# A change to a kernel

A Trainium2 kernel in raw Bass. Each change is traced through the code before it is run; then its result is given, and at the end why.

## The inputs

From the reference program:

~~~python
D_MODEL = 1024
BATCH = 1
SEQ = 256
DEPTH = 1
D_CONV = 512
CONV_GROUPS = 8
CONV_WIDTH = 3
HG_HEADS = 4
HG_KD = 128
HG_VD = 128
D_HG = HG_HEADS * HG_KD
D_MIX = D_CONV + D_HG
D_IN = 3 * D_CONV + 4 * D_HG
CHUNK = 32
PEER_HEADS = 8
N_KEYS = 128
N_EXPERTS = N_KEYS * N_KEYS
D_QUERY = 256
HALF_Q = D_QUERY // 2
PEER_TOPK = 16
TOKEN_BLOCK = 128
EPS = 1e-6
N_META = 16
GRID_W = 64
NA_WIN_ROWS = 8
NA_WIN_COLS = 16
NA_HEADS = 8
NA_HEAD_DIM = 64
NA_WIDTH = NA_HEADS * NA_HEAD_DIM
GLA_HEADS = 4
GLA_DK = 64
GLA_DV = 128
GLA_KW = GLA_HEADS * GLA_DK
GLA_VW = GLA_HEADS * GLA_DV
GLA_GATE_RANK = 16
GLA_GATE_TAU = 16.0
GLA_CHUNK = 64
MIX_WIDTH = NA_WIDTH + GLA_VW
IN_COLS = 3 * NA_WIDTH + 2 * GLA_KW + 2 * GLA_VW + 2 * GLA_GATE_RANK
D_FF = 2816
CONV_W = 3
RMS_EPS = 1e-6
_drawn_inputs = setup_inputs
def setup_inputs(seed=0):
    out = dict(first_inputs(seed))
    for name, value in second_inputs(seed + 1).items():
        if name != "x":
            out[name + "_2"] = value
    return out
def setup_inputs(seed=0):
    import zlib
    import numpy as np
    out = dict(_drawn_inputs(seed))
    spreads = {}
    factors = {'hg_lb_logits': 3.21, 'ffn_conv_b_2': 3.546}
    for name, (base, spread) in spreads.items():
        noise = np.random.default_rng([zlib.crc32(name.encode()), seed]).standard_normal(out[name].shape)
        drawn = base * np.exp(spread * noise) if base else spread * noise
        out[name] = __import__('jax').numpy.asarray(drawn.astype(out[name].dtype))
    for name, factor in factors.items():
        out[name] = (out[name] * factor).astype(out[name].dtype)
    return out
~~~

## The kernel

This version passes the check below. Parts that the changes do not touch are left out, as marked.

~~~python
import itertools
from contextlib import ExitStack
import numpy as np
import concourse.bass as bass
from concourse import mybir
ALU = mybir.AluOpType
ACT = mybir.ActivationFunctionType
AX = mybir.AxisListType
F32 = mybir.dt.float32
F32R = mybir.dt.float32r
U32 = mybir.dt.uint32
P = 128
T = 256
# ... lines 14 to 17 left out
NEG = -3.0e38
HALVES = (0, 1)
# ... lines 20 to 34 left out
        self.at = {name: i + 1 for i, name in enumerate(names)}
# ... lines 36 to 38 left out
    def by(self, name):
        self.made += 1
        assert self.at[name] == self.made, (name, self.made)
        return self.sem, 1
# ... lines 43 to 47 left out
    def add(self, name, emptied, hold=False):
        while self.turn % 8 in self.held:
            self.turn += 1
        b = self.turn % 8
        self.turn += 1
        self.tiles[name] = (b, self.left[b])
        self.left[b] = emptied
        if hold:
            self.held.add(b)
# ... lines 57 to 64 left out
def repeat(ap, n, at=1):
# ... lines 66 to 73 left out
def build(nc, xT, metaT, vec, keysT, rpb, w_in, w_out, wq, u_tab, v_tab, w_in2, up_f, up_b, w_o2,
          w_ff1, w_ff2, out):
    ctx = ExitStack()
    with ctx:
# ... lines 78 to 81 left out
        one = sb("one", [P, P])
# ... lines 83 to 95 left out
        arena = deck.enter_context(nc.sbuf_tensor("arena", [P, LOW], F32))
# ... lines 97 to 107 left out
        bank = Psum(ps)
# ... lines 109 to 128 left out
        XG = eight(arena[:, 10880:12928])
# ... lines 130 to 132 left out
        CC, CB, Q, KH, GG, VN, SG, E1, E2, E3, KN, AT = (take(1024) for _ in range(12))
# ... lines 134 to 138 left out
        bi = bias.rearrange("p (g t) -> p g t", g=16)
        take = cutter(2176, LOW)
        QT = take(4096).rearrange("p (g t) -> p g t", g=16)
        H0 = arena[:, 4352:6528].rearrange("p (k t) -> p k t", k=8)
# ... lines 143 to 229 left out
        def slot(n):
            s = place_of(n)
            space = ring if s < 2 else high
            s %= 2
            return space[:, s * 4096:(s + 1) * 4096].rearrange("p (k n) -> p k n", k=NK)
        slot_sem = [ctx.enter_context(nc.semaphore(f"slot{i}")) for i in range(4)]
# ... lines 236 to 245 left out
        R4, R8 = range(4), range(8)
        l_x = [line(f"xin{i}") for i in R4]
        l_vec, l_key, l_up, l_bias, l_meta, l_out = (line(n) for n in ("vec", "key", "up", "rpb", "meta", "out"))
        FIRST_IN = (line("first"), 16)
        VEC_IN, KEY_IN, UP_IN, BIAS_IN, META_IN = (l_vec, 16), (l_key, 16), (l_up, 32), (l_bias, 512), (l_meta, 16)
        const = steps("const", ["eps", "one", "id0", "ident", "b0", "b1", "blk", "m0", "mask1", "io0", "iota",
                                "upz", "bias0", "z0"])
        later = steps("later", [("b", h, r, x) for h in HALVES for r in R4 for x in HALVES] +
# ... lines 254 to 272 left out
        w_hi, w_lo, w_used = (steps(n, list(range(36))) for n in ("w_hi", "w_lo", "w_used"))
        q_a = steps("q_act", [(x, j) for j in R4 for x in ("e", "q")] + ["ln", "exp"])
        f_a = steps("f_act", list(R4) + ["ln", "exp", "lnf", "dec", "e1", "e2", "e3"])
        hg_v = steps("hg_dve", ["q", "f0", "f1", "f2", "f3", "kh", "G", "e3", "qd", "kd", "ke", "sg"])
# ... lines 277 to 293 left out
        WQ = [(0, j, i) for i in HALVES for j in R4] + [(c, j) for c in (1, 2, 3) for j in R4]
        wq_t = steps("wq_pe", WQ)
        wq_a = steps("wq_act", WQ)
        sc_t = steps("score_pe", [(i, c) for c in R4 for i in HALVES])
        sc_a = steps("score_act", [(i, c) for c in R4 for i in HALVES])
# ... lines 299 to 401 left out
        for j in R4:
            bank.add(("q", j), q_a["q", j])
# ... lines 404 to 439 left out
        def weave(conv, rec):
            for n in range(12):
                if n == 2:
                    next(rec, None)
                next(conv, None)
                for _ in range(2 if n < 2 else 1):
                    next(rec, None)
# ... lines 447 to 457 left out
        for i in HALVES:
            for j in R4:
                bank.add(("wq", 0, j, i), wq_a[0, j, i])
            if i == 0:
                bank.add("n2", n2.rs["ln"])
            bank.add(("sc", i, 0), sc_a[i, 0])
# ... lines 464 to 476 stand in the diff
            yield
# ... lines 478 to 487 left out
        def picks(turn, join):
            first = join(0)
            for k in range(PICKS + LAG):
                turn(k)
                if k > 128 + LAG and k % 4 == 3:
                    next(first, None)
            for _ in first:
                pass
# ... lines 496 to 501 stand in the diff
                    bank.add(("pay", m // 128, half), jn_v[m // 128]["p%d" % half], hold=True)
            if m in (128, 255):
                for half in HALVES:
                    bank.release(("pay", m // 255, half))
        picks(plan_turn, plan_join)
        def plan_linear():
# ... lines 508 to 517 left out
            for x in ("gv", "gs"):
                for j in R4:
                    bank.add((x, j), lin_a[x, j])
                    next(gate, None)
# ... lines 522 to 571 left out
        def braid(near, lin):
            turn, alive = 0, 2
            while alive:
                alive = 0
                for q in (near, lin, lin) if turn >= 12 else (near, lin):
                    if next(q, 7) != 7:
# ... lines 578 to 588 left out
        for half in HALVES:
# ... lines 590 to 597 left out
        def fresh(e, name):
            if bank.before(name) is not None:
                e.wait_ge(*bank.before(name))
            return bank[name]
# ... lines 602 to 607 left out
        for n, (c, _, _, last) in enumerate(jobs2):
# ... lines 609 to 616 left out
        def pieces(n, jobs, wh, wl):
            c, nk, j, _ = jobs[n]
            if c == 2:
                hi, lo = (x[:, n % 4, :].rearrange("p (k n) -> p k n", n=512) for x in (wh, wl))
                return slot(c)[:, 2 * j:2 * j + 2, :], hi, lo
            hi, lo = (x[:, n % 4, 0:128 * nk].rearrange("p (k n) -> p k n", n=128) for x in (wh, wl))
            return slot(c)[:, 0:nk, 128 * j:128 * j + 128], hi, lo
        def split_high(e, n, jobs, wh, wl, made, used):
# ... lines 625 to 629 left out
            elif n == 1 or jobs[n - 1][0] != jobs[n][0]:
# ... lines 631 to 650 left out
        def fp32_tile(e, b, w, j, M, X, N, done):
            for k in R8:
                m = e.matmul(b[0:M, 0:N], w[:, k, 128 * j:128 * j + M], X[:, k, :], start=(k == 0), stop=(k == 7))
            m.then_inc(*done)
# ... lines 655 to 666 left out
        def inverse_root(e, norm, name, N, rs, width):
# ... lines 668 to 670 left out
            e.activation(rs, rs, ACT.Exp, scale=-0.5).then_inc(*norm.rs.by("exp"))
# ... lines 672 to 681 left out
        def _(e):
            xv = xT.rearrange("(k p) t -> p k t", p=P)
            e.dma_start(slot(0)[:, :, 0:128], cols(w_in, 1536, 1664)[0][1]).then_inc(FIRST_IN[0], 16)
            for i in R4:
                e.dma_start(XT[:, 2 * i:2 * i + 2, :], xv[:, 2 * i:2 * i + 2, :]).then_inc(l_x[i], 16)
            for n, pieces_ in enumerate(chunks):
                if slot_user[n] is not None:
                    e.wait_ge(*freed[slot_user[n]])
                if n in (10, 11):
                    e.wait_ge(*w_used[35])
                for off, src in pieces_:
                    k, m = src.shape[1], src.shape[2]
# ... lines 694 to 700 stand in the diff
                        for h in R8:
                            src = bass.AP(rpb.tensor, (h * 7 + 3 - r) * 64 * 31 + 15, [[30, 64], [64 * 31, 4], [1, 64]])
                            dst = bi[64 * half:64 * half + 64, 2 * h + i, 16:L].rearrange("p (a c) -> p a c", c=64)
# ... lines 704 to 711 left out
        def _(e):
            def tile1(t, name, ready=None):
                multiply(e, t, fresh(e, name), jobs1, WH1, WL1, w_lo, w_used, XH1, XL1, 0, 8, 8, T, ready)
            for j in R4:
                tile1(j, ("q", j), None if j else lambda k, x: front["xl", k] if x else xh[k])
                if j == 1:
# ... lines 718 to 720 left out
                    e.matmul(b[:, 0:T], one[:, :], SQ[:, 0, :], start=True, stop=True)
                    for i in HALVES:
                        m = e.matmul(b[:, T + i:T + i + 1], SQ[:, 0, 128 * i:128 * i + 128], one[:, 0:1], start=True, stop=True)
# ... lines 724 to 728 left out
            for j in R4:
# ... lines 730 to 737 left out
                m.then_inc(*w_used.by(8 + j))
            for j in R4:
                tile1(12 + j, ("g", j))
            def conv_norm(j):
                b = fresh(e, ("cn", j))
                e.wait_ge(*cn_a[j, "sq"])
                e.matmul(b[:, 0:T], blk[:, :], four(CC)[:, j, :], start=True, stop=True).then_inc(*cn_t.by(j))
# ... lines 745 to 751 left out
            def recurrence():
                e.wait_ge(*const["ident"])
                e.wait_ge(*hg_v["ke"])
# ... lines 755 to 797 left out
                for half in HALVES:
                    b = fresh(e, ("hsum", half))
                    e.wait_ge(*r_a["sq"])
                    e.matmul(b[:, :], one[:, :], E2[:, 512 * half:512 * half + 512], start=True,
                             stop=True).then_inc(*r_t.by(("sum", half)))
# ... lines 803 to 805 left out
            def x1_tile(j, ks):
# ... lines 807 to 809 left out
                for k in ks:
                    if j == 0:
                        e.wait_ge(*mh[k])
                    e.matmul(b[:, 0:T], hi[:, k, :], XH1[:, k, :], start=(k == 0), stop=False)
                    e.matmul(b[:, 0:T], lo[:, k, :], XH1[:, k, :], start=False, stop=False)
                    if j == 0:
                        e.wait_ge(*(ml[1] if k in ON_POOL else ml[0])[k])
                    m = e.matmul(b[:, 0:T], hi[:, k, :], XL1[:, k, :], start=False, stop=(k == 3))
                if ks[-1] == 3:
                    m.then_inc(*w_used.by(28 + j))
# ... lines 820 to 827 left out
            def scores(i, c):
                b = fresh(e, ("sc", i, c))
                for g in R4:
                    if c == 0:
                        e.wait_ge(*wq_a[0, g, i])
                    elif i == 0:
                        e.wait_ge(*wq_a[c, g])
                    m = e.matmul(b[:, 128 * g:128 * g + 128], QT[:, 4 * c + g, 128 * i:128 * i + 128],
                                 KEY[:, 4 * c + g, :], start=True, stop=True)
                m.then_inc(*sc_t.by((i, c)))
            def turned(c):
                for x in turns(c):
                    src, i, h = (XG if x[0] == "h2" else XT), x[1], x[2]
                    b = fresh(e, ("turn", x))
                    for k in R4:
                        m = flip128(e, b[:, 128 * k:128 * k + 128], src[:, 4 * h + k, 128 * i:128 * i + 128])
                    m.then_inc(*turn_t.by(x))
            e.wait_ge(*landed[9])
            for i in HALVES:
                tk = slice(128 * i, 128 * i + 128)
                for j in R4:
                    b = fresh(e, ("wq", 0, j, i))
                    for k in R8:
                        if i == 0 and j == 0:
                            e.wait_ge(*xg_a[k])
                        m = e.matmul(b[:, 0:128], slot(9)[:, k, 128 * j:128 * j + 128], XG[:, k, tk], start=(k == 0),
                                     stop=(k == 7))
                    m.then_inc(*wq_t.by((0, j, i)))
# ... lines 856 to 860 left out
                    m.then_inc(*n2.sum.by(0))
                    e.wait_ge(*KEY_IN)
# ... lines 863 to 875 stand in the diff
                yield
                yield
# ... lines 878 to 890 left out
                for q in R4:
                    if i == 0:
                        e.wait_ge(*landed[13 + q])
                    for j in R4:
                        fp32_tile(e, fresh(e, ("jp", i, ("j", q, j))), slot(13 + q), j, P, UT[:, :, c0:c1], c1 - c0,
# ... lines 896 to 901 stand in the diff
                i, col = m // 128, m % 128
                src, here = gathered("v", m)
# ... lines 904 to 906 left out
                for half in HALVES:
                    mm = e.matmul(pay[half][:, :], DG[PE_AT[m] % 4], src[:, 512 * half:512 * half + 512],
# ... lines 909 to 918 left out
            def linear():
                e.wait_ge(*landed[17])
                fp32_tile(e, fresh(e, "z"), slot(17), 0, 32, UT, L, lin_t.by("z"))
# ... lines 922 to 933 left out
                for c, x in enumerate(("gv", "gs")):
                    e.wait_ge(*landed[18 + c])
                    for j in R4:
                        fp32_tile(e, fresh(e, (x, j)), slot(18 + c), j, P, UT, L, lin_t.by((x, j)))
                        next(gate, None)
# ... lines 939 to 1000 left out
            def near():
# ... lines 1002 to 1023 left out
                e.wait_ge(*later["once"])
# ... lines 1025 to 1093 left out
            for half in HALVES:
                for c, (k0, k1) in enumerate(((0, 8), (8, 16), (16, 22))):
                    for j in R4:
                        z = 4 * half + j
                        b = fresh(e, ("z", z)) if c == 0 else bank["z", z]
                        tile2(t, b, YH, YL, k0, k1, 22, (lambda k, x: y_v["l", k] if x else y_a["h", k]) if not half and not j else None)
# ... lines 1100 to 1112 left out
        def _(e):
            def exp_and_log():
                e.preload_act_table_set("natural_log_exp_and_others")
            def copy(to, src, done, scale=1.0):
                e.activation(to, src, ACT.Copy, scale=scale).then_inc(*done)
            def squares(norm, k, to, src):
                e.activation(to[:, k, :], src, ACT.Square).then_inc(*norm.sq.by(k))
            def split1(n):
                split_high(e, n, jobs1, WH1, WL1, w_hi, w_used)
            def sigmoid(x, s):
                e.activation(x, x, ACT.Ln, bias=1.0).then_inc(*s.by("ln"))
                e.wait_ge(*s["ln"])
                e.activation(x, x, ACT.Exp, scale=-1.0).then_inc(*s.by("exp"))
            exp_and_log()
            e.dma_start(vecs[:, :], vec).then_inc(l_vec, 16)
            split1(0)
            e.wait_ge(*VEC_IN)
            for k in R8:
                e.wait_ge(l_x[k // 2], 16)
                copy(XH1[:, k, :], XT[:, k, :], xh.by(k), V("norm_mix", k))
            split1(1)
            for k in R8:
                squares(n1, k, SQ, XT[:, k, :])
            split1(2)
# ... lines 1137 to 1142 left out
            split1(3)
            e.wait_ge(*n1.sum[0])
            for x, a, b in (("", RS1, bank["n1"][:, 0:T]), ("col ", RC1, bank["n1"][:, T:T + 2])):
                e.activation(a, b, ACT.Ln, bias=eps[:, 0:1], scale=1.0 / D).then_inc(*n1.rs.by(x + "ln"))
# ... lines 1147 to 1169 stand in the diff
            split1(13)
            e.activation(E2, GG, ACT.Exp, scale=-1.0).then_inc(*f_a.by("e2"))
# ... lines 1172 to 1182 stand in the diff
                e.activation(four(E1)[:, j, :], bank["g", j][:, 0:T], ACT.Exp, scale=-1.0).then_inc(*g_a.by(("e", j)))
                copy(four(SG)[:, j, :], bank["g", j][:, 0:T], g_a.by(("g", j)))
            e.wait_ge(*g_a["e", 3])
            sigmoid(E1, g_a)
# ... lines 1187 to 1189 left out
            def cn_root(j):
                r_ = four(RS)[:, j, :]
                e.wait_ge(*cn_t[j])
                e.activation(r_, bank["cn", j][:, 0:T], ACT.Ln, bias=eps[:, 0:1],
                             scale=1.0 / 64).then_inc(*cn_a.by((j, "ln")))
                e.wait_ge(*cn_a[j, "ln"])
                e.activation(r_, r_, ACT.Exp, scale=-0.5).then_inc(*cn_a.by((j, "exp")))
            def mix_high(k):
                e.wait_ge(*(cn_v[k] if k < 4 else hg_out[k - 4]))
# ... lines 1199 to 1211 stand in the diff
                            e.wait_ge(*w_used[27])
                            for k in MORDER[:6]:
# ... lines 1214 to 1219 stand in the diff
                mix_high(3)
            def recurrence():
                for i in HALVES:
                    e.wait_ge(*r_t["kn", i])
                    copy(KN3[:, i, :], bank["kn", i][:, :], r_a.by(("kn", i)))
                    yield
                for i in HALVES:
                    e.wait_ge(*r_t["at", i])
                    copy(AT3[:, i, :, :], four(bank["at", i][:, :]), r_a.by(("at", i)))
# ... lines 1229 to 1232 left out
                for i in HALVES:
                    copy(OT[:, :, 128 * i:128 * i + 128], four(bank["o", i][:, :]), r_a.by(("ot", i)))
# ... lines 1235 to 1237 left out
                for half in HALVES:
                    e.wait_ge(*r_t["sum", half])
                    if half == 0:
                        e.wait_ge(*hg_v["sg"])
                    e.activation(E1[:, 512 * half:512 * half + 512], bank["hsum", half][:, :], ACT.Ln, bias=eps[:, 0:1],
                                 scale=1.0 / 128).then_inc(*r_a.by(("ln", half)))
                e.wait_ge(*r_a["ln", 1])
# ... lines 1245 to 1251 stand in the diff
                copy(XG[:, k, :], XT[:, k, :], xg_a.by(k), V("norm_ffn", k))
                squares(n2, k, SQ, XT[:, k, :])
            def score(i, c):
                e.wait_ge(*sc_t[i, c])
                copy(SC[i][:, 512 * c:512 * c + 512], bank["sc", i, c][:, :], sc_a.by((i, c)), RC2[:, i:i + 1])
            def turned(c):
                for x in turns(c):
                    dst, i, h = (H2N if x[0] == "h2" else X1N)[x[1]], x[1], x[2]
                    e.wait_ge(*turn_t[x])
                    copy(dst[:, 512 * h:512 * h + 512], bank["turn", x][:, :], turn_a.by(x),
                         RC2[:, i:i + 1] if x[0] == "h2" else 1.0)
            for i in HALVES:
                tk = slice(128 * i, 128 * i + 128)
                for j in R4:
                    e.wait_ge(*wq_t[0, j, i])
                    copy(QT[:, j, tk], bank["wq", 0, j, i][:, 0:128], wq_a.by((0, j, i)))
                if i == 0:
# ... lines 1269 to 1271 left out
                    e.activation(RC2, RC2, ACT.Exp, scale=-0.5).then_inc(*n2.rs.by("exp"))
                    e.wait_ge(*n2.rs["exp"])
# ... lines 1274 to 1287 stand in the diff
                ss = SM[:, 16 + i:17 + i]
                yield
# ... lines 1290 to 1294 left out
                e.activation(ss, ss, ACT.Exp, scale=-0.5).then_inc(*a.by("exp"))
# ... lines 1296 to 1302 left out
                for k in R8:
                    e.wait_ge(*v["t", k])
                    squares(njs[i], k, sq, H0[:, k, c0:c1])
# ... lines 1306 to 1308 left out
                for q, (dst, sc) in enumerate(((NQ, (0.125,) * 4), (NKT, (1.0,) * 4), (NV, (1.0,) * 4),
                                               (GQK, (0.125, 0.125, 1.0, 1.0)))):
                    for j in R4:
                        e.wait_ge(*t["j", q, j])
                        copy(dst[:, j, c0:c1], bank["jp", i, ("j", q, j)][:, 0:c1 - c0], a.by(("j", q, j)), sc[j])
                        yield
            def turn(k):
# ... lines 1316 to 1329 left out
                n = PE_AT[m]
                e.wait_ge(*wgt[m // 16])
# ... lines 1332 to 1337 stand in the diff
                for i, (t0, n) in enumerate(KEYS if x == "na" else TT):
                    e.wait_ge(*nt_t[x][i])
                    copy(dst[0:n, i, :], bank[x, i][0:n, :], nt_a[x].by(i))
                    yield
            def linear():
                e.wait_ge(*lin_t["z"])
                copy(ZT, bank["z"][0:32, 0:L], lin_a.by("z"))
                yield
                def gates():
                    yield
                    e.wait_ge(*dk_v["abs"])
                    e.activation(EB, EB, ACT.Exp, scale=-1.0).then_inc(*dk_a.by("exp"))
                    e.wait_ge(*dk_a["exp"])
# ... lines 1351 to 1361 left out
                for x, dst in (("gv", GV), ("gs", GS)):
                    for j in R4:
                        e.wait_ge(*lin_t[x, j])
                        copy(dst[:, j, :], bank[x, j][:, 0:L], lin_a.by((x, j)))
                        next(gate, None)
# ... lines 1367 to 1369 left out
                for i, d in ID:
# ... lines 1371 to 1374 left out
                    for hh in HALVES:
                        e.wait_ge(*am_t[i, d, hh])
                        copy(dst.rearrange("p (a b c) -> p b a c", a=2, b=2)[:, hh, :, :],
# ... lines 1378 to 1382 left out
                def silu():
                    for h in R4:
# ... lines 1385 to 1389 left out
                        e.activation(x, x, ACT.Exp, scale=-1.0).then_inc(*gs_a.by((h, "exp")))
                        yield
                gate = silu()
                for n, _ in enumerate(SDP):
                    yield
                    if n % 4 == 3:
                        next(gate)
                e.wait_ge(*nt_t["gl"][2])
                for pair in HALVES:
                    yield
                    for h in (2 * pair, 2 * pair + 1):
                        e.wait_ge(*og_t[h])
                        copy(OG[:, h, :], bank["og", h][:, 0:L], og_a.by(h))
# ... lines 1403 to 1407 left out
                for h in R4:
# ... lines 1409 to 1412 left out
                    e.activation(rg4[:, h, :], rg4[:, h, :], ACT.Exp, scale=-0.5).then_inc(*og_a.by((h, "exp")))
# ... lines 1414 to 1480 left out
            def y_high(k):
                e.wait_ge(*y_v["m", k])
                copy(YH[:, k, :], YT[k % 2], y_a.by(("h", k)))
# ... lines 1484 to 1487 left out
            for t, (k, g) in enumerate(TG):
# ... lines 1489 to 1498 left out
                copy(PAD[q][:, 1:273], bank["ff", k, g][:, 0:L], ff_a.by((k, g, "pad")))
# ... lines 1500 to 1510 left out
            for half in HALVES:
                for c in range(3):
                    for j in R4:
                        split2(t + 3)
                        z = 4 * half + j
                        if c == 2:
                            e.wait_ge(*f_used[t])
                            copy(ZR[:, z, :], bank["z", z][:, 0:L], z_a.by((z, "c")))
# ... lines 1519 to 1522 left out
            for i in HALVES:
                e.wait_ge(*out_t[i, 1])
                copy(OUT[:, i, 512:1024], bank["out", i, 1][:, :], out_a.by(i))
        @block.vector
        def _(e):
            def split1(n):
                split_low(e, n, jobs1, WH1, WL1, w_hi, w_lo)
            split1(0)
# ... lines 1531 to 1535 left out
            split1(1)
            halve(e, "n1", SQ, n1.sq[7])
            split1(2)
# ... lines 1539 to 1551 left out
            split1(3)
            def by_root(x, j, n):
                if n == 0:
                    e.wait_ge(*n1.rs["exp"])
                e.wait_ge(*w_used[n])
# ... lines 1557 to 1570 stand in the diff
                x = four(E2)[:, j, :]
# ... lines 1572 to 1585 stand in the diff
            e.wait_ge(*f_a["e2"])
            e.tensor_tensor(E2, E2, KH, ALU.mult).then_inc(*hg_v.by("kd"))
# ... lines 1588 to 1596 stand in the diff
            def conv_norm(j):
                e.wait_ge(*cn_a[j, "exp"])
                e.scalar_tensor_tensor(out=MIX[:, j, :], in0=four(CB)[:, j, :], scalar=V("conv_gain", j),
                                       in1=four(RS)[:, j, :], op0=ALU.mult, op1=ALU.mult).then_inc(*cn_v.by(j))
            def mix_low(k):
                e.wait_ge(*mh[k])
# ... lines 1603 to 1621 stand in the diff
                    e.tensor_scalar(y, U[:, j, 0:256], V("conv_w", j), None, ALU.mult).then_inc(*cb_v.by((j, 0)))
                    for i in (1, 2):
                        e.wait_ge(*cb_v[j, i - 1])
                        e.scalar_tensor_tensor(out=y, in0=U[:, j, i:i + 256], scalar=V("conv_w", 4 * i + j), in1=y,
                                               op0=ALU.mult, op1=ALU.add).then_inc(*cb_v.by((j, i)))
                    e.wait_ge(*cb_v[j, 2])
# ... lines 1628 to 1634 stand in the diff
                            mix_low(k)
# ... lines 1636 to 1645 stand in the diff
                yield
                yield
# ... lines 1648 to 1663 left out
                e.wait_ge(*r_a["exp"])
                e.tensor_tensor(E1, E1, SG, ALU.mult).then_inc(*hg_out.by("gate"))
                e.wait_ge(*hg_out["gate"])
                for j in R4:
                    e.scalar_tensor_tensor(out=MIX[:, 4 + j, :], in0=OT[:, j, :], scalar=V("hg_gain", 0),
# ... lines 1669 to 1677 stand in the diff
                TX = tix[:, 32 * h:32 * h + 32].rearrange("p (g k) -> p g k", k=16)
                TV = TVs[h].rearrange("p (g k) -> p g k", k=16)
# ... lines 1680 to 1683 left out
                def top16(src, vals, idx, g):
# ... lines 1685 to 1687 left out
                    e.match_replace(src, vals[:, 0:8], src, NEG).then_inc(*sel.by((h, ("cut", g))))
# ... lines 1689 to 1694 left out
                e.wait_ge(*sc_a[i, c // 2])
# ... lines 1696 to 1735 left out
                e.tensor_scalar(GT[i][:, 16 * c:16 * c + 16], CV, CV[:, 0:1], None, ALU.subtract).then_inc(*sel.by((h, "g0")))
# ... lines 1737 to 1747 left out
            def join(i):
# ... lines 1749 to 1758 left out
                for half in HALVES:
                    xs = x[:, 512 * half:512 * half + 512]
                    e.tensor_tensor(xs, bank["pay", i, half][:, :], xs, ALU.add).then_inc(*v.by(f"p{half}"))
# ... lines 1762 to 1764 left out
                e.wait_ge(*a["exp"])
                e.tensor_scalar(x, x, ss, None, ALU.mult).then_inc(*v.by("xn"))
                yield
                for c in HALVES:
                    e.wait_ge(*t["t", c])
                    for k in range(4 * c, 4 * c + 4):
                        e.tensor_scalar(H0[:, k, 16 + 128 * i:144 + 128 * i],
# ... lines 1772 to 1774 left out
                e.wait_ge(*njs[i].rs["exp"])
                for k in R8:
                    scaled(e, njs[i], k, H0[:, :, c0:c1], "mix_pre", SC[i][:, 1600:1600 + c1 - c0], UT[:, :, c0:c1])
                yield
                yield
# ... lines 1780 to 1785 stand in the diff
                if k < PICKS:
                    src, here = gathered("u", k)
# ... lines 1788 to 1792 left out
                if k % 16 == 1 and 16 < k < PICKS + 16:
                    h = k // 16 - 1
                    i, cols_ = h // 8, slice(16 * (h % 8), 16 * (h % 8) + 16)
# ... lines 1796 to 1802 stand in the diff
                    return
                n = ON_DVE.index(m)
# ... lines 1805 to 1808 left out
                if n == 0:
                    e.wait_ge(*wq_t[3, 3])
# ... lines 1811 to 1820 left out
            def linear():
                yield
                def gates():
# ... lines 1824 to 1837 left out
                    e.wait_ge(*later["mask2"])
# ... lines 1839 to 1864 left out
                for _ in range(8):
                    next(gate, None)
# ... lines 1867 to 1873 left out
                for n, (s, d, pair) in enumerate(SDP):
# ... lines 1875 to 1889 left out
                    if n % 4 == 3:
                        e.wait_ge(*gs_a[h, "exp"])
# ... lines 1892 to 1901 left out
                for h in R4:
                    e.wait_ge(*og_a[h, "exp"])
# ... lines 1904 to 1909 left out
            def near():
# ... lines 1911 to 1919 left out
                e.wait_ge(*later["b", 1, 3, 1])
# ... lines 1921 to 1980 left out
                e.wait_ge(*nn.rs["exp"])
# ... lines 1982 to 1985 left out
            e.wait_ge(*n4.rs["exp"])
            for k in R8:
                scaled(e, n4, k, WR, "mix_post", RS2, UT)
                if k % 2:
                    e.wait_ge(*n4.out[k - 1])
                    e.tensor_tensor(H1[:, k - 1, :], H0[:, k - 1, :], UT[:, k - 1, :], ALU.add).then_inc(*h1_s[0].by(k - 1))
# ... lines 1992 to 1994 left out
            e.wait_ge(*n5.rs["exp"])
# ... lines 1996 to 2026 left out
            e.wait_ge(*n6.rs["exp"])
# ... lines 2028 to 2036 left out
        def _(e):
# ... lines 2038 to 2045 left out
            e.affine_select(out=ident[:, :], in_=ident[:, :], compare_op=ALU.not_equal, fill=1.0, base=0,
                            pattern=[[-1, P]], channel_multiplier=1).then_inc(*const.by("ident"))
# ... lines 2048 to 2053 left out
            e.iota(iota16u[:, :], pattern=[[1, 16]], base=0, channel_multiplier=0).then_inc(*const.by("io0"))
            e.wait_ge(*const["io0"])
            e.tensor_copy(iota16[:, :], iota16u[:, :]).then_inc(*const.by("iota"))
            constant("upz", upz[:, :], 0.0, "iota")
            constant("bias0", bias[:, :], 0.0, "upz")
# ... lines 2059 to 2074 stand in the diff
                e.affine_select(out=v, in_=v, compare_op=ALU.is_ge, fill=0.0, base=0, pattern=[[0, 4], [1, 128]],
                                channel_multiplier=-1).then_inc(*r_g.by((i, 0)))
                e.wait_ge(*r_g[i, 0])
                e.affine_select(out=v, in_=v, compare_op=ALU.is_ge, fill=0.0, base=0,
                                pattern=[[0, 4], [-32, 4], [0, 32]], channel_multiplier=1).then_inc(*r_g.by((i, 1)))
                e.wait_ge(*r_g[i, 1])
            for k in ON_POOL:
# ... lines 2082 to 2092 stand in the diff
                                     in_offset=bass.IndirectOffsetOnAxis(ap=ids[:, k:k + 1], axis=0)
                                     ).then_inc(l_g[BUFFER[g]], 16)
            e.wait_ge(*row_used(users[EARLY - 1][-1]))
            e.memset(mask2[:, :], 1.0).then_inc(*later.by("m0"))
            m2v = mask2.rearrange("p (j t) -> p j t", t=L)
            e.wait_ge(*later["m0"])
            e.memset(m2v[:, :, 0:1], 0.0).then_inc(*later.by("m1"))
            e.wait_ge(*later["m1"])
            e.memset(grid(m2v)[:, :, :, 0:1], 0.0).then_inc(*later.by("mask2"))
            e.wait_ge(*later["mask2"])
            e.wait_ge(*nt_a["na"][2])
            e.memset(VNA[0:96, 2, :], 0.0).then_inc(*later.by("twice"))
            e.wait_ge(*later["twice"])
            e.memset(VNA[96:112, 2, :], 0.0).then_inc(*later.by("once"))
            e.wait_ge(*later["once"])
            for i, d in ID:
                n = TT[i][1]
                v = AM[0:16, 64 * d:64 * d + 64] if i == 0 else (AG, AG2)[i - 1][d]
                cm, st, base = (-1, 1, 0) if d == 0 else (1, -1, -1)
                e.wait_ge(*am_a[i, d, 1])
                e.affine_select(out=v, in_=v, compare_op=ALU.is_ge, fill=0.0, base=base, pattern=[[0, 4], [st, n]],
                                channel_multiplier=cm).then_inc(*am_g.by((i, d, 0)))
                e.wait_ge(*am_g[i, d, 0])
                if i:
                    cm, st, base = (1, -64, 0) if d == 0 else (-1, 64, 63)
                    e.affine_select(out=v, in_=v, compare_op=ALU.is_ge, fill=0.0, base=base,
                                    pattern=[[0, 4], [st, 2], [0, 64]], channel_multiplier=cm).then_inc(*am_g.by((i, d, 1)))
                    e.wait_ge(*am_g[i, d, 1])
            for k in (1, 3, 5, 7):
                e.wait_ge(*n4.out[k])
                e.tensor_tensor(H1[:, k, :], H0[:, k, :], UT[:, k, :], ALU.add).then_inc(*h1_s[1].by(k))
# ... lines 2124 to 2138 left out
def _col(a):
    return np.ascontiguousarray(np.asarray(a).reshape(-1, P).T)
def kernel(**inputs):
# ... lines 2142 to 2148 left out
    arrays = {
        "xT": np.ascontiguousarray(g["x"][0].T),
        "metaT": np.ascontiguousarray(g["meta_tokens_2"].T),
        "vec": np.ascontiguousarray(np.concatenate(parts, axis=1)),
        "keysT": np.ascontiguousarray(g["peer_keys"][0].reshape(16, P, P).transpose(2, 0, 1)),
        "rpb": np.ascontiguousarray(np.broadcast_to(g["na_rel_bias_2"][0][:, 4:11, None, :], (8, 7, 64, 31))),
        "w_in": g["w_in"][0], "w_out": g["w_out"][0], "wq": g["peer_wq"][0],
# ... lines 2156 to 2164 left out
    args.append(nc.dram_tensor("out_0", (T, D), F32, kind="ExternalOutput").ap())
# ... lines 2166 to 2168 left out
~~~

## The check

Each version is built for the chip and then run in the instruction-level simulator with its race detector on. The run must end, and the outputs must be finite and agree with the reference within bounds. A version can fail by a data race, a semaphore race, a deadlock, NaN or inf, wrong values, a read of memory that it has not written, or a refusal by the build. The simulator fills memory that was never written with NaN and refuses most reads of bytes that still belong to an earlier tile.

## Change 1, to the kernel above

~~~diff
--- before.py
+++ after.py
@@ -464,13 +464,27 @@
             if i == 0:
                 for x in turns(0):
                     bank.add(("turn", x), turn_a[x])
-        for c in (1, 2, 3):
-            for j in R4:
-                bank.add(("wq", c, j), wq_a[c, j])
-            for i in HALVES:
-                bank.add(("sc", i, c), sc_a[i, c])
+        def query_turns(k, tile, score, turned):
+            for c, ats in ((2, (20, 23, 26, 29, 32)), (3, (38, 42, 46, 50, 54))):
+                if k in ats[:4]:
+                    tile(c, ats.index(k))
+                elif k == ats[4]:
+                    for i in HALVES:
+                        score(i, c)
+                elif k == ats[4] + 2:
+                    turned(c)
+        def plan_tile(c, j):
+            bank.add(("wq", c, j), wq_a[c, j])
+        def plan_score(i, c):
+            bank.add(("sc", i, c), sc_a[i, c])
+        def plan_turned(c):
             for x in turns(c):
                 bank.add(("turn", x), turn_a[x])
+        for j in R4:
+            plan_tile(1, j)
+        for i in HALVES:
+            plan_score(i, 1)
+        plan_turned(1)
         def plan_join(i):
             yield
             yield
@@ -496,6 +510,7 @@
             for _ in join(1):
                 pass
         def plan_turn(k):
+            query_turns(k, plan_tile, plan_score, plan_turned)
             m = k - LAG
             if m in (0, 128):
                 for half in HALVES:
@@ -694,7 +709,7 @@
                     e.dma_start(slot(n)[:, 0:k, off:off + m], src).then_inc(slot_sem[place_of(n)], 16)
                 if n == 6:
                     e.dma_start(KEY, keysT).then_inc(l_key, 16)
-                if n == 1:
+                if n == 6:
                     e.wait_ge(*const["bias0"])
                     for r in R4:
                         half, i = r % 2, r // 2
@@ -863,13 +878,14 @@
                 scores(i, 0)
                 if i == 0:
                     turned(0)
-            for c in (1, 2, 3):
+            def query_tile(c, j):
                 e.wait_ge(*landed[9 + c])
-                for j in R4:
-                    fp32_tile(e, fresh(e, ("wq", c, j)), slot(9 + c), j, P, XG, T, wq_t.by((c, j)))
-                for i in HALVES:
-                    scores(i, c)
-                turned(c)
+                fp32_tile(e, fresh(e, ("wq", c, j)), slot(9 + c), j, P, XG, T, wq_t.by((c, j)))
+            for j in R4:
+                query_tile(1, j)
+            for i in HALVES:
+                scores(i, 1)
+            turned(1)
             def join(i):
                 x, v, a, t = X1N[i], jn_v[i], jn_a[i], jn_t[i]
                 c0, c1 = SPAN[i]
@@ -896,6 +912,7 @@
                                   t.by(("j", q, j)))
                         yield
             def turn(k):
+                query_turns(k, query_tile, scores, turned)
                 m = k - LAG
                 if m < 0 or m in ON_DVE:
                     return
@@ -1147,23 +1164,21 @@
                 e.wait_ge(*n1.rs[x + "ln"])
                 e.activation(a, a, ACT.Exp, scale=-0.5).then_inc(*n1.rs.by(x + "exp"))
             for j in R4:
-                if j:
-                    split1(3 + j)
+                split1(4 + j)
                 e.wait_ge(*front["q", j])
                 e.activation(four(E1)[:, j, :], bank["q", j][:, 0:T], ACT.Exp, scale=-1.0).then_inc(*q_a.by(("e", j)))
                 copy(four(Q)[:, j, :], bank["q", j][:, 0:T], q_a.by(("q", j)), float(P) ** -0.5)
             e.wait_ge(*q_a["e", 3])
             sigmoid(E1, q_a)
             for j in R4:
-                split1(7 + j)
+                split1(8 + j)
                 e.wait_ge(*front["f", j])
                 e.activation(four(E2)[:, j, :], bank["f", j][:, 0:T], ACT.Exp, scale=-1.0).then_inc(*f_a.by(j))
             e.wait_ge(*f_a[3])
             sigmoid(E2, f_a)
-            split1(11)
+            split1(12)
             e.wait_ge(*hg_v["f3"])
             e.activation(E3, E2, ACT.Ln).then_inc(*f_a.by("lnf"))
-            split1(12)
             e.wait_ge(*hg_v["G"])
             e.activation(DEC, g3[:, :, 31:32].rearrange("p n c -> p (n c)"), ACT.Exp).then_inc(*f_a.by("dec"))
             e.activation(E1, GG, ACT.Exp).then_inc(*f_a.by("e1"))
@@ -1172,11 +1187,11 @@
             e.wait_ge(*hg_v["e3"])
             e.activation(E3, E3, ACT.Exp).then_inc(*f_a.by("e3"))
             split1(14)
-            e.wait_ge(*w_used[11])
+            split1(15)
             for i in HALVES:
                 copy(VN3[:, i, :], bank["v", i][:, :], v_a.by(i), RC1[:, i:i + 1])
             for j in R4:
-                split1(15 + j)
+                split1(16 + j)
                 e.wait_ge(*front["g", j])
                 if j == 0:
                     e.wait_ge(*hg_v["qd"])
@@ -1199,13 +1214,14 @@
                 copy(XH1[:, k, :], MIX[:, k, :], mh.by(k))
             def conv():
                 for j in R4:
-                    split1(19 + j)
+                    split1(20 + j)
                     yield
                 for j in R4:
-                    split1(23 + j)
+                    split1(24 + j)
                     yield
                 for j in R4:
-                    split1(27 + j)
+                    if j < 3:
+                        split1(28 + j)
                     if j:
                         cn_square(j - 1)
                         if j == 3:
@@ -1214,6 +1230,7 @@
                                 mix_high(k)
                         cn_root(j - 1)
                     yield
+                split1(31)
                 cn_square(3)
                 mix_high(2)
                 cn_root(3)
@@ -1245,7 +1262,6 @@
                 e.activation(E1, E1, ACT.Exp, scale=-0.5).then_inc(*r_a.by("exp"))
                 yield
             weave(conv(), recurrence())
-            split1(31)
             for k in R8:
                 split1(32 + k)
                 e.wait_ge(*x1_v[k])
@@ -1274,14 +1290,14 @@
                 score(i, 0)
                 if i == 0:
                     turned(0)
-            for c in (1, 2, 3):
-                for j in R4:
-                    e.wait_ge(*wq_t[c, j])
-                    copy(QT[:, 4 * c + j, :], bank["wq", c, j][:, 0:T], wq_a.by((c, j)))
-                for i in HALVES:
-                    score(i, c)
-                turned(c)
-            e.dma_start(H0[:, :, 0:16], metaT.rearrange("(k p) t -> p k t", p=P)).then_inc(l_meta, 16)
+            def query_tile(c, j):
+                e.wait_ge(*wq_t[c, j])
+                copy(QT[:, 4 * c + j, :], bank["wq", c, j][:, 0:T], wq_a.by((c, j)))
+            for j in R4:
+                query_tile(1, j)
+            for i in HALVES:
+                score(i, 1)
+            turned(1)
             def join(i):
                 x, v, a, t = X1N[i], jn_v[i], jn_a[i], jn_t[i]
                 c0, c1 = SPAN[i]
@@ -1332,6 +1348,9 @@
                 if n >= 4:
                     e.wait_ge(*pay_t[ON_PE[n - 4]])
                 copy(DG[n % 4], ident[:, :], dg_a.by(m), WW[m // 128][:, m % 128:m % 128 + 1])
+                query_turns(k, query_tile, score, turned)
+                if k == 60:
+                    e.dma_start(H0[:, :, 0:16], metaT.rearrange("(k p) t -> p k t", p=P)).then_inc(l_meta, 16)
             picks(turn, join)
             e.wait_ge(*jn_t[1]["j", 3, 3])
             def natural(x, dst):
@@ -1557,14 +1576,14 @@
                 b = bank[x, j][:, 0:T]
                 e.tensor_tensor(b, b, RS1, ALU.mult).then_inc(*front.by((x, j)))
             for j in R4:
-                if j:
-                    split1(3 + j)
                 by_root("q", j, j)
-            e.wait_ge(*q_a["exp"])
-            e.tensor_tensor(Q, Q, E1, ALU.mult).then_inc(*hg_v.by("q"))
+                split1(4 + j)
             for j in R4:
-                split1(7 + j)
                 by_root("f", j, 4 + j)
+                split1(8 + j)
+                if j == 0:
+                    e.wait_ge(*q_a["exp"])
+                    e.tensor_tensor(Q, Q, E1, ALU.mult).then_inc(*hg_v.by("q"))
             e.wait_ge(*f_a["exp"])
             e.wait_ge(*lower["omlb"])
             for j in R4:
@@ -1572,14 +1591,13 @@
                 e.tensor_scalar(x, x, omlb[:, j:j + 1], lb[:, j:j + 1], ALU.mult, ALU.add).then_inc(*hg_v.by(f"f{j}"))
             e.wait_ge(*hg_v["f3"])
             e.tensor_scalar(KH, E2, -1.0, 1.0, ALU.mult, ALU.add).then_inc(*hg_v.by("kh"))
-            split1(11)
+            split1(12)
             e.wait_ge(*f_a["lnf"])
             e.wait_ge(*const["mask1"])
             e.tensor_tensor_scan(GG, mask1, E3, 0.0, ALU.mult, ALU.add).then_inc(*hg_v.by("G"))
             e.wait_ge(*hg_v["G"])
             e.tensor_tensor(E3.rearrange("p (n c) -> p n c", c=32), widen(g3[:, :, 31], 32), g3,
                             ALU.subtract).then_inc(*hg_v.by("e3"))
-            split1(12)
             e.wait_ge(*f_a["e1"])
             e.tensor_tensor(Q, Q, E1, ALU.mult).then_inc(*hg_v.by("qd"))
             split1(13)
@@ -1588,9 +1606,10 @@
             e.wait_ge(*f_a["e3"])
             e.tensor_tensor(E3, E3, KH, ALU.mult).then_inc(*hg_v.by("ke"))
             split1(14)
+            split1(15)
             for j in R4:
-                split1(15 + j)
                 by_root("g", j, 12 + j)
+                split1(16 + j)
             e.tensor_tensor(RSQ, RS1, RS1, ALU.mult).then_inc(*front.by("square"))
             e.wait_ge(*g_a["exp"])
             e.tensor_tensor(SG, SG, E1, ALU.mult).then_inc(*hg_v.by("sg"))
@@ -1603,19 +1622,19 @@
                 e.tensor_tensor(XL1[:, k, :], MIX[:, k, :], XH1[:, k, :], ALU.subtract).then_inc(*ml[0].by(k))
             def conv():
                 for j in R4:
-                    split1(19 + j)
                     if j == 0:
                         e.wait_ge(*front["square"])
                     e.wait_ge(*w_used[16 + j])
                     e.tensor_tensor(four(CC)[:, j, :], bank["cc", j][:, 0:T], RSQ, ALU.mult).then_inc(*cc_v.by(j))
+                    split1(20 + j)
                     yield
                 for j in R4:
-                    split1(23 + j)
                     y = four(CB)[:, j, :]
                     e.wait_ge(*cc_v[j])
                     e.wait_ge(*w_used[20 + j])
                     e.tensor_tensor(U[:, j, 2:258], bank["u", j][:, 0:T], four(CC)[:, j, :],
                                     ALU.mult).then_inc(*u_v.by(j))
+                    split1(24 + j)
                     if j == 0:
                         e.wait_ge(*const["z0"])
                     e.wait_ge(*u_v[j])
@@ -1628,7 +1647,6 @@
                     e.tensor_tensor(y, y, RS1, ALU.mult).then_inc(*cb_v.by((j, 3)))
                     yield
                 for j in R4:
-                    split1(27 + j)
                     y = four(CB)[:, j, :]
                     if j == 3:
                         for k in (0, 4, 6):
@@ -1636,10 +1654,13 @@
                     e.wait_ge(*cb_v[j, 3])
                     e.wait_ge(*w_used[24 + j])
                     e.tensor_tensor(y, bank["cb", j][:, 0:T], y, ALU.mult).then_inc(*cb_v.by((j, 4)))
+                    if j < 3:
+                        split1(28 + j)
                     if j:
                         conv_norm(j - 1)
                     yield
                 mix_low(2)
+                split1(31)
                 conv_norm(3)
                 mix_low(3)
             def recurrence():
@@ -1669,9 +1690,9 @@
                                            in1=four(E1)[:, j, :], op0=ALU.mult, op1=ALU.mult).then_inc(*hg_out.by(j))
             weave(conv(), recurrence())
             for k in R8:
-                split1(31 + k)
                 e.wait_ge(*w_used[28 + k])
                 e.tensor_tensor(XT[:, k, :], bank["x1", k][:, 0:T], XT[:, k, :], ALU.add).then_inc(*x1_v.by(k))
+                split1(32 + k)
             halve(e, "n2", SQ, n2.sq[7])
             def select(h):
                 i, c = h // 8, h % 8
@@ -1780,6 +1801,8 @@
                 for _ in JP:
                     yield
             selecting = itertools.chain.from_iterable(select(h) for h in HEADS[1:])
+            for _ in range(11):
+                next(selecting)
             def turn(k):
                 if k in (0, 128):
                     e.wait_ge(*turn_a["h2", k // 128, 1])
@@ -1796,7 +1819,7 @@
                     e.wait_ge(*gel[h])
                     e.wait_ge(*gate_v[h, "out"])
                     e.tensor_tensor(WW[i][:, cols_], AA[i][:, cols_], GT[i][:, cols_], ALU.mult).then_inc(*wgt.by(h))
-                for _ in range(2 if k < 7 else 1):
+                if k >= 8:
                     next(selecting, None)
                 m = k - LAG
                 if m not in ON_DVE:
@@ -2059,16 +2082,6 @@
             e.wait_ge(*const["bias0"])
             constant("z0", U[:, :, 0:2], 0.0)
             e.wait_ge(*const["z0"])
-            e.wait_ge(*BIAS_IN)
-            for half in HALVES:
-                for r in R4:
-                    v = bi[64 * half:64 * half + 64, :, 16 + 64 * r:80 + 64 * r]
-                    e.affine_select(out=v[:, :, 0:48], in_=v[:, :, 0:48], compare_op=ALU.is_ge, fill=NEG, base=8,
-                                    pattern=[[0, 16], [1, 48]], channel_multiplier=-1).then_inc(*later.by(("b", half, r, 0)))
-                    e.wait_ge(*later["b", half, r, 0])
-                    e.affine_select(out=v[:, :, 16:64], in_=v[:, :, 16:64], compare_op=ALU.is_ge, fill=NEG, base=-9,
-                                    pattern=[[0, 16], [-1, 48]], channel_multiplier=1).then_inc(*later.by(("b", half, r, 1)))
-                    e.wait_ge(*later["b", half, r, 1])
             for i in HALVES:
                 v = AT[:, 512 * i:512 * i + 512]
                 e.wait_ge(*r_a["at", i])
@@ -2082,11 +2095,22 @@
                 e.wait_ge(*mh[k])
                 e.tensor_tensor(XL1[:, k, :], MIX[:, k, :], XH1[:, k, :], ALU.subtract).then_inc(*ml[1].by(k))
                 e.wait_ge(*ml[1][k])
+            e.wait_ge(*BIAS_IN)
+            def near_mask(half, r, x):
+                v = bi[64 * half:64 * half + 64, :, 16 + 64 * r:80 + 64 * r]
+                if x:
+                    e.wait_ge(*later["b", half, r, 0])
+                e.affine_select(out=v[:, :, 16:64] if x else v[:, :, 0:48], in_=v[:, :, 16:64] if x else v[:, :, 0:48],
+                                compare_op=ALU.is_ge, fill=NEG, base=-9 if x else 8,
+                                pattern=[[0, 16], [-1 if x else 1, 48]],
+                                channel_multiplier=1 if x else -1).then_inc(*later.by(("b", half, r, x)))
             for g, (kind, k) in enumerate(GATHERS):
+                if g >= 96 and g % 16 == 0 and g < 352:
+                    near_mask((g - 96) // 128, (g - 96) // 32 % 4, (g - 96) // 16 % 2)
                 if kind == "u" and k % 16 == 0:
                     e.wait_ge(*sel[k // 16, "ids"])
                 if g == WIDER:
-                    e.wait_ge(*sc_t[1, 3])
+                    e.wait_ge(*sc_t[1, 1])
                 if FORMER[g] is not None:
                     e.wait_ge(*row_used(FORMER[g]))
                 e.indirect_dma_start(out=gbuf[BUFFER[g]], out_offset=None, in_=u_tab if kind == "u" else v_tab,
~~~

### Trace

1. The hunks in order.
- Plan: banks for `("wq",c,j)`, `("sc",i,c)` and `("turn",x)` with c=2,3 move into `plan_turn`, at k=20,23,26,29,32,34 and 38,42,46,50,54,56.
- Sync: the rpb DMAs move from n==1 to n==6.
- PE: query tiles, scores and turns for c=2,3 move into `turn`.
- ACT: `split1` runs one tile earlier, w_used[11] is no longer waited on directly, the query work moves into `turn`, and the metaT DMA goes to k==60.
- DVE: the splits shift and `selecting` is paced differently.
- Pool: the masks move into the gather loop, and `WIDER` waits on sc_t[1,1].

2. Bank order. Does the PE take banks in planned order? `plan_turn` calls `query_turns` before the pay `bank.add`, and the PE `turn` also calls it first. Both use the same k and the same helper. `add` skips `held` banks, so wq tiles planned while pay is open avoid those two. Within k=32 the order is (0,2),(1,2) on PE, ACT and plan, which matches `steps("score_pe", [(i, c) for c in R4 ...])`. Closed.

3. Split ring, q and f, where `WH1[:, n % 4]` has four places. ACT j=0: split 4 replaces tile 0 and needs w_used[0]. Tile 0 needs only split 0, already made. j=3: split 7 needs w_used[3], and split 3 is made. DVE does `by_root("q", j, j)`, which waits w_used[j], then split 4+j, which needs w_hi[4+j]. ACT makes that before it waits on front["q",j]. There is no cycle. For f, ACT finishes the q sigmoid before split 8, so DVE's wait on q_a["exp"] after split 8 is met. `hg_v` still begins "q","f0".

4. Middle of the front. Split 12 on ACT comes before its wait on hg_v["f3"]. DVE reaches split 12 after "kh" and needs w_hi[12], which ACT posts without DVE's later work. ACT needs "G", then "e3", and DVE makes both before split 13. Does dropping `e.wait_ge(*w_used[11])` expose bank v? Split 15 reuses the place of tile 11, so its ring wait must be on that same tile. The body of `split_high` is left out, but the earlier version relied on that reuse wait too. The v copies stand after split 15. Splits 16+j need the g tiles, made from splits 12 to 15, which are ready.

5. Conv weave. In step n ACT waits on PE conv tile 16+n through split 20+n. DVE already waited on exactly that tile in the same step: `e.wait_ge(*w_used[16 + j])`. At j=1 of the third stage ACT does split 29 (needs w_used[25]) and then cn_square(0). Could PE hold tile 25 behind conv_norm(0), which waits on cn_a[0,"sq"]? The PE conv loop is left out. DVE's printed order, tile first and then `conv_norm(j - 1)`, is the mirrored form, but the PE order cannot be read. This remains open.

6. End of conv. At j=3 there is no split. ACT passes w_used[27], does the mix highs, then split 31 in the tail. DVE's tail does mix_low(2), which needs mh[2]; ACT's mix_high(2) follows split 31 and needs cn_v[2], made in DVE step j=3. Then DVE does split 31 and conv_norm(3), and ACT's mix_high(3) waits for that. No cycle. DVE now calls up to split 39; jobs end at 35. It called 38 before and ACT called 39 already, so calls past the end are tolerated for these numbers.

7. Bias. The rpb DMAs at n==6 still follow const["bias0"]. BIAS_IN is still 32 DMAs × 16 = 512. Pool waits on it before the gather loop, after the AT masks and the ON_POOL work. SP at n==6 waits on nothing that Pool produces later in the printed lines.

8. Masks. g=96+16n, n=0..15 gives half=n//8, r=(n//2)%4, x=n%2. First g=96 is (0,0,0), g=112 is (0,0,1), last g=336 is (1,3,1). The order equals the `later` list. x=1 overlaps x=0 in columns 16 to 48 and waits on ("b",half,r,0). The next r is 64 columns away. DVE waits on ("b",1,3,1), value 16. Could "m0" supply that count? It is a later Pool memset, and the Trainium skill's GPSIMD reference says each core starts the next instruction only after its own share, and completion needs all eight cores. The last mask therefore completes first. Closed.

9. `WIDER` with sc_t[1,1]. QT is 2176:6272, 256 columns a group, so c=0,1 fill 2176:4224 and c=2 starts at 4224. If the wider gather buffers lie over c≥2 or KEY, scores at k=32 and 54 would be raced. H0 begins at 4352, so exactly two 1024-wide rows fit at 2176:4224, the part released by sc_t[1,1]. The `gbuf` lines are left out; the numbers fit the new wait.

10. metaT into H0. H0[:,k,0:16] starts at 4352+272k, inside QT groups for c=2,3. ACT issues the DMA at k=60, after `score(i, 3)` at k=54 waited on sc_t[1,3]. All QT reads are complete. Closed, given that step 11 holds.

11. ACT placement. `query_turns` stands at the end of ACT's `turn`, after `n = PE_AT[m]`. A turn with m<0 or m in ON_DVE presumably returns before it. That needs LAG ≤ 20 and no ON_DVE member at the listed k. wgt[0] is made at DVE k=17, so LAG of 18 to 20 is possible. The listed k cover every residue mod 3, 4, 5 and 7, so a dense ON_DVE from the start would break `by`'s assertion. A late ON_DVE fits. The definition is left out.

12. DVE `if n == 0: e.wait_ge(*wq_t[3, 3])`. That tile is now at PE k=50. With ON_DVE[0]+LAG below 33, DVE would stop before k=33, wgt would stop, and PE would not reach 50. With a first member at or past about k=50 it is free. DVE carries `selecting` for most of the loop, which favours a late list; unproven.

13. Selecting. Eleven steps, then one per turn from k=8: k+4 after turn k. Heads of about 12 steps finish near k=12h-4, before row 16h is read. Head 4 starts near k=33 and needs sc_a[0,2], ACT k=32. Head 6 starts near k=57 and needs sc_a[0,3], ACT k=54. Both producers lie behind. The step count per head is partly hidden.

14. Weighing. No printed line yields a certain fault. The riskiest new access is metaT into H0 over QT, closed by ACT's `e.wait_ge(*sc_t[i, c])` at k=54. What remains open, beside the PE order of step 5, is where ON_DVE starts: an early start would give a deadlock on wq_t[3,3], or a build assertion. The printed lines point to a pass.

Verdict before the run: it passes the check (chance of passing: 68 in 100).

### Result

The version failed with a data race.

~~~text
RaceCondition: Serialization hazard (Pool instruction with Q7 core 4 reading SBUF partitions 64-79 then Pool instruction with Q7 core 0 reading SBUF partitions 64-79): the earlier instruction completes at semaphore $183 >= 384 and engine Pool has only waited for $183 >= 368 when the current instruction issues; two Q7 cores both reading, or both writing, the same 16 SBUF partitions at the same time can corrupt data and hang the Pool engine (seen on trn2 hardware). Make the Pool engine wait for the earlier instruction's completion before it issues the current one.
Earlier instruction:
I-11043 :  PL DMACopy out=[dt.float32@arena_set+21568:[[25300, 128], [1, 1024]]] in=[dt.float32@in_u_tab_set:[[1024, 16384], [1, 1024]], dt.uint32@ids_set+118:[[256, 128], [1, 1]], R[Pool_last_index_11041]] queue=qPoolDynamic mode=Copy oob_is_err=True cce_op=AluOpType.bypass single_packet=False ant_dge_precooked=False  update:S[g0]+=16
Current instruction:
I-11072 :  PL TensorScalarAffineSelect out=[dt.float32@bias_set+278544:[[4352, 64], [272, 16], [1, 48]]] in=[R[Pool_val_-10374682_11073], dt.float32@bias_set+278544:[[4352, 64], [272, 16], [1, 48]]] base=8 pattern=[[0, 16], [1, 48]] channel_multiplier=-1 compare_op=AluOpType.is_ge fill_value=nan  update:S[later]++1
~~~

## Trying a fix

The current instruction is the mask at `bias_set+278544`: 64 × 4352 + 16, so half 1, r 0, x 0, issued at g = 224. Its operand starts at partition 64, so Q7 core 0 takes partitions 64-79. The earlier gather, `ids_set+118`, has core 4 reading them; it completes at `g0` 384, and Pool has waited only for 368. The change set this off by calling `near_mask` among gathers in flight. The loop's `row_used(FORMER[g])` waits cover only older users of a buffer, so likely several gathers are open. Before each half 1 mask Pool must wait for every issued gather on every buffer's semaphore. The same slip stands behind the mask: the next gather follows without a wait on `later`. Half 0 starts at partition 0, so its cores agree.

~~~diff
--- before.py
+++ after.py
@@ -2105,5 +2105,10 @@
                                 pattern=[[0, 16], [-1 if x else 1, 48]],
                                 channel_multiplier=1 if x else -1).then_inc(*later.by(("b", half, r, x)))
+                if half:
+                    e.wait_ge(*later["b", half, r, x])
             for g, (kind, k) in enumerate(GATHERS):
+                if g >= 224 and g % 16 == 0 and g < 352:
+                    for b in sorted({BUFFER[x] for x in range(g)}):
+                        e.wait_ge(l_g[b], 16 * sum(BUFFER[x] == b for x in range(g)))
                 if g >= 96 and g % 16 == 0 and g < 352:
                     near_mask((g - 96) // 128, (g - 96) // 32 % 4, (g - 96) // 16 % 2)
~~~

Every gather issued before a half 1 mask is now complete when the mask issues, and the mask is complete before the next gather. The waits count only gathers that Pool has already issued, so they cannot form a cycle. The risk is the count: it holds only if this loop alone raises the `l_g` semaphores, 16 a gather. Later parts of the kernel, past this stop, could still show a second fault, though the change touches little there. Chance of passing: 84 in 100.

The patched version passed the check.

The run confirms that the waits before and after the half 1 masks together cure the reported hazard without a deadlock; the patched version was not run on a chip. The wait behind the mask was not tested alone. All 16 masks stay among the gathers, as the change intended. Given up is the overlap of the eight half 1 masks with gathers in flight. The wait before an x=1 mask is now redundant for half 1.

## Why change 1 failed

The deciding rule comes from the message: two Q7 cores must not both read, or both write, the same 16 partitions at once. Before the change, the 16 bias masks ran ahead of the first gather, each followed by its own `later` wait, so neither kind of instruction was in flight beside the other. A chip would be exposed too: the hazard is real on trn2.

The trace in hindsight. Step 8 went wrong. It tested mask against mask ("The next r is 64 columns away") and mask against the `m0` count, then wrote "Closed". It never set a mask beside its new neighbours, the `e.indirect_dma_start(...)` calls on Pool before and after it. It cited cores running ahead on their own shares but used that only for the semaphore count.

The printed lines were enough to see it: the slice `bi[64 * half:64 * half + 64, ...]` starts at partition 64 for half=1, while `ids[:, k:k + 1]` starts at 0. The hunk also drops the wait that stood behind each x=1 mask.

Step 14 then named the metaT DMA as the riskiest access and did not weigh the masks; its sentence "No printed line yields a certain fault" is false. The deadlock or assertion left open in steps 5, 11 and 12 did not occur: the patched version keeps those lines and passed. The sums in steps 7 and 10, and the pacing k+4 in step 13, hold when recounted.

To carry over. When a Pool compute instruction is moved among other Pool instructions, gathers included, compare the start partitions of neighbouring Pool operands. Where they differ so that two Q7 cores both read, or both write, the same 16 partitions, look for a wait that shows the earlier instruction complete, in both directions.
